# A change to a kernel

A Trainium2 kernel in raw Bass. Each change is traced through the code before it is run; then its result is given, and at the end why.

## The inputs

From the reference program:

~~~python
D_MODEL = 1024
BATCH = 1
SEQ = 1024
DEPTH = 2
CTX_LEN = 256
GRID_W = 64
N_MIXERS = 3
ROPE_BASE = 10000.0
EPS = 1e-6
BLOCK = 128
A_HEADS = 16
A_KV_HEADS = 4
A_GROUP = A_HEADS // A_KV_HEADS
A_HEAD_DIM = D_MODEL // A_HEADS
A_WIDTH = A_HEADS * A_HEAD_DIM
A_KV_WIDTH = A_KV_HEADS * A_HEAD_DIM
A_IN = 2 * A_WIDTH + 2 * A_KV_WIDTH
WINDOW = 128
B_HEADS = 16
B_NOPE = 64
B_ROPE = 32
B_V = 64
B_Q_LORA = D_MODEL // 2
B_KV_LORA = D_MODEL // 4
B_WIDTH = B_HEADS * B_V
B_IN = B_Q_LORA + B_KV_LORA + B_ROPE + B_WIDTH
C_INNER = 2 * D_MODEL
C_HEAD_DIM = 64
C_HEADS = C_INNER // C_HEAD_DIM
C_GROUPS = 4
C_HPG = C_HEADS // C_GROUPS
C_STATE = 128
C_CONV_K = 3
C_CHUNK = 128
C_CONV_DIM = C_INNER + 2 * C_GROUPS * C_STATE
C_IN = C_INNER + C_CONV_DIM + 2 * C_HEADS
DT_MIN = 1e-3
DT_MAX = 1e-1
F32 = jnp.float32
PLE_DIM = 256
RET_HEADS = 4
RET_HEAD_DIM = 128
SB_HEADS = 4
SB_HEAD_DIM = 128
RET_WIDTH = RET_HEADS * RET_HEAD_DIM
SB_WIDTH = SB_HEADS * SB_HEAD_DIM
def setup_inputs(seed=0):
    out = dict(first_inputs(seed))
    for name, value in second_inputs(seed + 1).items():
        if name != "x":
            out[name + "_2"] = value
    return out
def setup_inputs(seed=0):
    import zlib
    import numpy as np
    out = dict(_drawn_inputs(seed))
    spreads = {}
    factors = {'ctx': 3.677,
     'ada_b': 6.358,
     'norm_g': 8.0,
     'a_sink': 8.0,
     'b_q_norm': 8.0,
     'b_w_uq': 3.401,
     'b_kv_norm': 8.0,
     'rwkv_w1_2': 21.515,
     'rwkv_w2_2': 8.0,
     'rwkv_a0_2': 4.103,
     'rwkv_a1_2': 3.935,
     'rwkv_a2_2': 3.957,
     'rwkv_lnx_bias_2': 8.0}
    for name, (base, spread) in spreads.items():
        noise = np.random.default_rng([zlib.crc32(name.encode()), seed]).standard_normal(out[name].shape)
        drawn = base * np.exp(spread * noise) if base else spread * noise
        out[name] = __import__('jax').numpy.asarray(drawn.astype(out[name].dtype))
    for name, factor in factors.items():
        out[name] = (out[name] * factor).astype(out[name].dtype)
    return out
~~~

## The kernel

This version passes the check below. Parts that the changes do not touch are left out, as marked.

~~~python
import math
from contextlib import ExitStack, contextmanager
import numpy as np
import concourse.bass as bass
from concourse import mybir
from concourse.alu_op_type import AluOpType as ALU
F32 = mybir.dt.float32
ACT = mybir.ActivationFunctionType
AX = mybir.AxisListType
P = 128
D = 1024
KD = D // P
CTX_TILES, X_TILES = 2, 8
# ... lines 14 to 94 left out
    def did(self, instruction, signal=None):
# ... lines 96 to 115 left out
    def __init__(self, nc, mem, name, core, x, bank, gain, shift, rows, final=None):
        sem = lambda n: nc.alloc_semaphore(f"{name}_{n}")
        self.core, self.x, self.bank, self.gain, self.shift, self.final = core, x, bank, gain, shift, final
# ... lines 119 to 156 left out
    def __init__(self, nc, mem, name, core, gain, shift, psum, one_row=False, hT=None):
        self.gain, self.shift, self.psum = gain, shift, psum
# ... lines 159 to 209 left out
        self.psum = mem.enter_context(nc.psum_tensor("psum", [P, 8 * BANK], F32))
# ... lines 211 to 224 left out
def thin_product(pe, bank, left, right, done, second_half=None):
# ... lines 226 to 355 left out
        self.core, self.a, self.rows_out = core, a, rows_out
# ... lines 357 to 362 left out
        self.bank, self.col_bank = core.banks(0), core.banks(1)
# ... lines 364 to 422 left out
        core, part = self.core, 2 * KD
# ... lines 424 to 440 left out
def window_qkv(nc, core, a, qT, kT, v, w_q, q_in, x_in, hT, hT_dram, mask, mask_in, sink_rows, sink_in):
    name = "wq"
    NT, H, KV = ALL_TILES, A_HEADS, A_KV * A_DIM
# ... lines 444 to 595 left out
def window_attend(nc, core, a, qT, kT, v, o, mask, mask_in, sink_rows, sink_in, prefetch):
# ... lines 597 to 604 left out
    with ExitStack() as mem:
# ... lines 606 to 611 left out
        (sink_made, s_made, s_read, neg_made, p_made, pT_made, pT_moved, fifth_made, fifth_moved, pv_made, oT_moved,
         over_steps, over_made, back_read) = (nc.alloc_semaphore(f"{name}_{n}") for n in (
             "sink_made", "s_made", "s_read", "neg_made", "p_made", "pT_made", "pT_moved", "fifth_made", "fifth_moved",
             "pv_made", "oT_moved", "over_steps", "over_made", "back_read"))
# ... lines 616 to 623 left out
        with nc.Block() as block:
# ... lines 625 to 628 left out
            def _(act):
# ... lines 630 to 644 left out
                for u in range(U + BACK):
# ... lines 646 to 650 left out
                    if u >= 5 and j == 0 and w < U // 4:
# ... lines 652 to 656 left out
                        act.activation(oT[:, w % 2, :, :], o_bank.rearrange("p (j q) -> p j q", j=4), ACT.Copy).then_inc(oT_moved, 1)
            @block.vector
            def _(dve):
# ... lines 660 to 691 left out
                def normed(u):
# ... lines 693 to 695 left out
                    dve.tensor_tensor(out, fifth_bank[:, 2 * P:3 * P].rearrange("p (b d) -> p b d", b=2),
                                      fan(total[:, t % 2, 2 * p:2 * p + 2], A_DIM), ALU.mult).then_inc(back_read, 1)
# ... lines 698 to 717 left out
            def _(pe):
                def scores(u):
                    t, p = tile(u), pair(u)
                    if u:
                        pe.wait_ge(s_read, 2 * u)
                    runs, at = [], 0
                    for k in tiles(u):
                        if runs and runs[-1][0] + runs[-1][1] == k and at % BANK:
                            runs[-1][1] += 1
                        else:
                            runs.append([k, 1, at])
                        at += P
                    for k, n, at in runs:
                        for b in range(2):
                            rows = slice(b * A_DIM, (b + 1) * A_DIM)
                            last = pe.matmul(s_banks[b][:, at:at + n * P], qT[rows, p, t * P:(t + 1) * P], kT[rows, p // 4, k * P:(k + n) * P],
                                             start=True, stop=True)
                    last.then_inc(s_made, 1)
# ... lines 736 to 743 left out
                def sixth_bank(u):
                    if u >= 2:
                        pe.wait_ge(fifth_moved, sum(fifths[:u - 1]))
                    if u > BACK:
                        pe.wait_ge(back_read, u - BACK)
# ... lines 749 to 751 left out
                    if u >= BACK:
                        n = u - BACK
                        pe.wait_ge(oT_moved, n // 4 + 1)
                        last = pe.transpose(fifth_bank[:, 2 * P:3 * P], oT[:, (n // 4) % 2, n % 4, :], core.ident)
                    last.then_inc(fifth_made, 1)
                def values(u):
                    p = pair(u)
                    pe.wait_ge(pT_moved, 2 * u + 2)
                    if fifths[u]:
                        pe.wait_ge(fifth_moved, sum(fifths[:u + 1]))
                    if u >= 4 and u % 4 == 0:
                        pe.wait_ge(oT_moved, u // 4)
                    for n, k in enumerate(tiles(u)):
                        for b in range(2):
                            rows, g = slice(b * A_DIM, (b + 1) * A_DIM), (p // 4) * 2 + b
                            last = pe.matmul(o_bank[rows, (p % 4) * P:(p % 4 + 1) * P], v[:, k, g * A_DIM:(g + 1) * A_DIM], pT[:, u % 2, b, n, :],
                                             start=(n == 0), stop=(n == len(tiles(u)) - 1))
                    last.then_inc(pv_made, 1)
                for u in range(U + BACK):
                    if u < U:
                        scores(u)
# ... lines 773 to 776 left out
                    if 2 <= u <= U + 1:
                        values(u - 2)
# ... lines 779 to 872 left out
def latent_gate_and_project(nc, core, o, w_gate, w_gate_in, t1, first_in, w_later, hT, hT_dram, w_out, gate_row, final, following):
# ... lines 874 to 876 left out
    with ExitStack() as mem:
# ... lines 878 to 884 left out
        (b22_in, pair1_in, pair2_in, pair3_in, gate_in, wo_in, scaled, t1_made, t2_made, t3_made, t4_made, silu12_made, silu22_made, silu21_made,
         og11_made, og12_made, og22_made, og21_made, ogT_made, ogT_read, x11_made, x12_made, x22_made, x21_made) = (
            nc.alloc_semaphore(f"{name}_{n}") for n in (
# ... lines 888 to 897 left out
        ahead = Ahead(nc, mem, f"{name}_next", core, core.x[:, CTX_TILES, :], core.banks(4, 2), norm_columns[:, :], None, [o[:, n, :] for n in range(2)], final_gain[:, :])
        with nc.Block() as block:
            @block.sync
            def _(sp):
# ... lines 902 to 908 left out
                sp.dma_start(final_gain[:, :], final[0].partition_broadcast(P)).then_inc(ahead.constants_in, 16)
                sp.dma_start(norm_columns[:, :], columns_of(final[1]), allow_slow_non_contiguous=True).then_inc(ahead.constants_in, 16)
# ... lines 911 to 961 left out
            def _(act):
# ... lines 963 to 988 left out
                ahead.act(act, (x12_made, 1))
            @block.vector
            def _(dve):
# ... lines 992 to 1053 left out
                for j in range(PAIRS, J):
                    c11(j)
                    if j == J - 1:
                        ahead.dve_scale(dve, 2)
                        pair(j, nothing, lambda: ahead.dve_columns(dve, (seven.made4, J - 1)), nothing)
# ... lines 1059 to 1061 left out
            def _(pe):
# ... lines 1063 to 1086 left out
                for j in range(J):
# ... lines 1088 to 1098 left out
                    if j == J - 1:
                        ahead.pe_transpose(pe)
# ... lines 1101 to 1111 left out
def window_gate_and_project(nc, core, a, o, w0, w0_in, w_gate, hT, hT_dram, w_out, rows, next_gain, next_shift, following):
# ... lines 1113 to 1120 left out
    with ExitStack() as mem:
# ... lines 1122 to 1128 left out
        (b12_in, b22_in, pair1_in, pair2_in, pair3_in, pair4_in, gate_in, wo_in, wo21_in, wo12_in, t1_made, t2_made, t3_made, t4_made, silu12_made, silu22_made, silu21_made,
         og11_made, og12_made, og22_made, og21_made, ogT_made, ogT_read, times_made, x11_made, x12_made, x22_made, x21_made) = (
            nc.alloc_semaphore(f"{name}_{n}") for n in (
# ... lines 1132 to 1145 left out
        ahead = Ahead(nc, mem, f"{name}_next", core, core.x[:, CTX_TILES, :], core.banks(0, 2), next_gain, next_shift, [o[:, n, :] for n in range(2)])
        with nc.Block() as block:
# ... lines 1148 to 1236 left out
            def _(act):
# ... lines 1238 to 1266 left out
                ahead.act(act, (x12_made, NEXT_PAIR + 1))
            @block.vector
            def _(dve):
# ... lines 1270 to 1319 left out
                for j in range(J):
# ... lines 1321 to 1328 left out
                    if j == J - 1:
                        later.dve_sums(dve, CHUNKS - 1)
                        later.dve_columns(dve)
                        ahead.dve_scale(dve, 0)
# ... lines 1333 to 1346 left out
                    if j == J - 1:
                        dve.wait_ge(later.modulated, 2)
                        ahead.dve_columns(dve, (seven.made4, J - 1))
# ... lines 1350 to 1354 left out
            def _(pe):
# ... lines 1356 to 1387 left out
                for j in range(J):
# ... lines 1389 to 1402 left out
                    if j == J - 1:
                        pe.wait_ge(later.modulated, 2)
                        pe.wait_ge(later.sums_made, len(later.gates))
                        ahead.pe_transpose(pe)
# ... lines 1407 to 1422 left out
def latent_projections(nc, core, a, q_dram, qr_dram, k_dram, kr_dram, v_dram, hT, hT_dram, w_cq, w_cq_in, pair0, pair0_in):
# ... lines 1424 to 1453 left out
    with ExitStack() as mem:
# ... lines 1455 to 1475 left out
        with nc.Block() as block:
# ... lines 1477 to 1701 left out
            def _(pe):
# ... lines 1703 to 1738 left out
                def values(i):
                    at = slice((i % GROUP) * P, (i % GROUP + 1) * P)
                    for half in range(2):
                        bank = free(ring_at[("v", i, half)])
                        for k in range(VB):
                            last = pe.matmul(bank.rearrange("p (h d) -> p h d", h=H // 2), cT[:, group_of(i) % 2, QB + k, at],
                                             w_v[:, k, half * (H // 2):(half + 1) * (H // 2), :],
                                             start=(k == 0), stop=(k == VB - 1))
                        last.then_inc(ring_made, 1)
# ... lines 1748 to 1769 left out
                for s in range(STEPS + 1):
# ... lines 1771 to 1780 left out
                    if s >= 1:
# ... lines 1782 to 1784 left out
                        values(s - 1)
# ... lines 1786 to 1794 left out
def latent_attention(nc, core, q_dram, qr_dram, k_dram, kr_dram, v_dram, o, pair0, prefetch):
# ... lines 1796 to 1805 left out
    with ExitStack() as mem:
# ... lines 1807 to 1815 left out
        kr_in, s_made, top_made, neg_made, p_made, pT_made, o_made, oT_moved, back_made, inverse_made, back_read = (
            nc.alloc_semaphore(f"{name}_{n}") for n in (
                "kr_in", "s_made", "top_made", "neg_made", "p_made", "pT_made", "o_made", "oT_moved", "back_made", "inverse_made", "back_read"))
        s_banks, pT_banks, o_banks = [core.banks(n) for n in range(4)], [core.banks(4 + n) for n in range(TURNS)], [core.banks(7)[:, n * 2 * P:(n + 1) * 2 * P] for n in range(2)]
        slot = lambda g: (g // GROUPS_OF_PAIR) % 2
        tile = lambda g: 2 * (g % GROUPS_OF_PAIR)
        def operands(g):
            s = slot(g)
            if g < GROUPS_OF_PAIR:
                return tuple(pair0[n] for n in ("q", "k", "qr", "kr", "v"))
            return qT[:, s, :], kT[:, s, :], qr[:, s, :], kr[:, :], v[:, s, :, :]
        with nc.Block() as block:
            @block.sync
            def _(sp):
                values_of = v_dram.rearrange("(t p) n -> p t n", p=P)
                def load(p):
                    slot = p % 2
                    done = pair_in[slot]
                    both = lambda t: t[2 * p:2 * p + 2].rearrange("h d t -> (h d) t")
                    sp.dma_start(qT[:, slot, :], both(q_dram)).then_inc(done, 16)
                    sp.dma_start(kT[:, slot, :], both(k_dram)).then_inc(done, 16)
                    for h in range(2):
                        for i in range(2):
                            rows = slice(unit(h, i) * B_ROPE, (unit(h, i) + 1) * B_ROPE)
                            sp.dma_start(qr[rows, slot, :], qr_dram[2 * p + h]).then_inc(done, 16)
                    sp.dma_start(v[:, slot, :, :], values_of[:, :, 2 * p * B_V:(2 * p + 2) * B_V]).then_inc(done, 16)
                load(1)
                for n in range(4):
                    sp.dma_start(kr[n * B_ROPE:(n + 1) * B_ROPE, :], kr_dram).then_inc(kr_in, 16)
                load(2)
                sp.wait_ge(o_made, 2 * GROUPS_OF_PAIR)
                prefetch(sp)
                for p in range(3, PAIRS):
                    sp.wait_ge(o_made, 2 * GROUPS_OF_PAIR * (p - 1))
                    load(p)
            @block.scalar
            def _(act):
                one_table(act)
                def exp(g, j):
                    act.wait_ge(neg_made, 2 * g + j // 2 + 1)
                    act.activation(s_sb[:, g % 2, j, :], s_sb[:, g % 2, j, :], ACT.Exp, bias=negm[:, g % 2, j:j + 1],
                                   accum_out=total[:, g % 2, j:j + 1]).then_inc(p_made, 1)
                def move(g, f):
                    h, at = f // (FILLS // 2), f % (FILLS // 2)
                    act.wait_ge(pT_made, FILLS * g + f + 1)
                    if g and at == 0:
                        act.wait_ge(o_made, 2 * (g - 1) + h + 1)
                    turn = (FILLS * g + f) % TURNS
                    act.activation(pT[:, h, at * BANK:(at + 1) * BANK], pT_banks[turn], ACT.Copy).then_inc(pT_moved[turn], 1)
                exp(0, 0)
                exp(0, 1)
                for g in range(G):
                    move(g, 0)
                    move(g, 1)
                    exp(g, 2)
                    for n in range(2, 5):
                        move(g, n)
                    exp(g, 3)
                    for n in range(5, 8):
                        move(g, n)
                    if g + 1 < G:
                        exp(g + 1, 0)
                    move(g, 8)
                    move(g, 9)
                    if g + 1 < G:
                        exp(g + 1, 1)
            @block.vector
            def _(dve):
                def read_scores(g, c, j):
                    if c == 0 and g >= 2:
                        dve.wait_ge(pT_made, FILLS * (g - 1))
                    dve.wait_ge(s_made, NC * g + c + 1)
                    cols = CHUNKS[c]
                    dve.tensor_scalar(s_sb[:, g % 2, j, cols], s_banks[j][:, 0:cols.stop - cols.start], SCALE, NEG, ALU.mult, ALU.max,
                                      accum_out=smax[:, g % 2, j, c:c + 1]).then_inc(s_read[j % 2], 1)
                def maxima(g, h):
                    rows = slice(2 * h, 2 * h + 2)
                    for i in range(2):
                        dve.wait_ge(s_read[i], 2 * (NC * g + NC - 1) + h + 1)
                    dve.tensor_reduce(top[:, g % 2, rows], smax[:, g % 2, rows, :], mybir.AxisListType.X, ALU.max).then_inc(top_made, 1)
# ... lines 1896 to 1902 stand in the diff
                def normalise(g, h):
                    rows = slice(2 * h, 2 * h + 2)
                    head = 2 * (g // GROUPS_OF_PAIR) + h
# ... lines 1906 to 1927 stand in the diff
                                read_scores(g + 1, 2, unit(h, i))
                            maxima(g + 1, h)
            @block.tensor
            def _(pe):
                def scores(g, c):
                    s, cols, chunk = slot(g), CHUNKS[c], NC * g + c
                    width = cols.stop - cols.start
                    if c == 0 and g and g % GROUPS_OF_PAIR == 0:
                        pe.wait_ge(pair_in[s], LOADS * 16 * (g // (2 * GROUPS_OF_PAIR) + s))
                    q_of, k_of, qr_of, kr_of, _ = operands(g)
                    queries = lambda i: slice((tile(g) + i) * P, (tile(g) + i + 1) * P)
                    for i in range(2):
                        if chunk:
                            pe.wait_ge(s_read[i], 2 * chunk)
                        for h in range(2):
                            rows = slice(h * B_NOPE, (h + 1) * B_NOPE)
                            pe.matmul(s_banks[unit(h, i)][:, 0:width], q_of[rows, queries(i)], k_of[rows, cols], start=True, stop=False)
                    if chunk == NC * GROUPS_OF_PAIR:
                        pe.wait_ge(kr_in, 4 * 16)
                    for h in range(2):
                        for i in range(2):
                            rows = slice(unit(h, i) * B_ROPE, (unit(h, i) + 1) * B_ROPE)
                            last = pe.matmul(s_banks[unit(h, i)][:, 0:width], qr_of[rows, queries(i)], kr_of[rows, cols], start=False, stop=True)
                    last.then_inc(s_made, 1)
                def fill(g, f):
                    pe.wait_ge(p_made, 4 * g + (BLOCKS * f + BLOCKS - 1) // KT + 1)
                    turn, turned = (FILLS * g + f) % TURNS, (FILLS * g + f) // TURNS
                    if turned:
                        pe.wait_ge(pT_moved[turn], turned)
                    for n in range(BLOCKS):
                        j, t = (BLOCKS * f + n) // KT, (BLOCKS * f + n) % KT
                        last = pe.transpose(pT_banks[turn][:, n * P:(n + 1) * P], s_sb[:, g % 2, j, t * P:(t + 1) * P], core.ident)
                    last.then_inc(pT_made, 1)
# ... lines 1961 to 1968 stand in the diff
                            last = pe.matmul(o_banks[h][i * B_V:(i + 1) * B_V, 0:P], v_of[:, t, h * B_V:(h + 1) * B_V],
# ... lines 1970 to 2000 stand in the diff
                        fill(g, 7)
                        fill(g, 8)
                        fill(g, 9)
class StickStart:
    LAST, CHUNK = 4, X_TILES // 2
    def __init__(self, nc, mem, core, o, weights):
        name, W = "sp", R_HEADS * R_DIM
        self.core, self.weights = core, weights
        self.first = mem.enter_context(nc.sbuf_tensor(f"{name}_hT", [P, KD, self.CHUNK * P], F32))[:, :, :]
        self.block = lambda t: self.first[:, :, t * P:(t + 1) * P]
        dead_x = core.x[:, 0:CTX_TILES, :].rearrange("p t (s k n) -> p (t s) k n", s=2, n=P)
        self.rows, self.turned = None, None
        self.first_p1 = o[:, 3, W:]
        self.seven = Seven(nc, mem, f"{name}_seven", [core.banks(n) for n in range(4)], [dead_x[:, n, :, :] for n in range(4)], self.sums)
        self.t2 = core.x[:, CTX_TILES + 6:CTX_TILES + 8, :].rearrange("p t (h n) -> p (t h) n", n=BANK)
        self.t1_made, self.t2_made = (nc.alloc_semaphore(f"{name}_t{n}_made") for n in (1, 2))
        self.hT_in = {t: nc.alloc_semaphore(f"{name}_hT_in{t}") for t in range(X_TILES) if t != self.LAST}
        self.w_v, self.w_g = (weights.at[f"w{n}"][:, :, :] for n in range(2))
    def sums(self, j):
        r = self.rows if j < X_TILES // 2 else self.turned
        return (r[:, j % 2, :] if j else self.first_p1), r[:, 2, :], r[:, 3, :]
    def sp_first(self, sp, hT_dram):
        sp.dma_start(self.block(0), hT_dram[0]).then_inc(self.hT_in[0], 16)
    def pool_s1_s2(self, pool, before, count):
        pool.wait_ge(self.hT_in[0], 16)
        pool.wait_ge(before.made5, count)
        self.seven.pool_s1(pool, 0, self.block(0))
        pool.wait_ge(before.made6, count)
        self.seven.pool_s2(pool, 0, self.core.hT)
    def pool_s4(self, pool, before, count):
        pool.wait_ge(before.made3, count)
        self.seven.pool_s4(pool, 0, self.core.hT)
    def pool_s3(self, pool, before, count):
        pool.wait_ge(before.made7, count)
        self.seven.pool_s3(pool, 0, self.core.hT, self.block(0))
    def act_p1(self, act):
        act.wait_ge(self.seven.made1, 1)
        act.activation(self.first_p1, self.seven.x[0], ACT.Copy).then_inc(self.seven.p1_read, 1)
    def dve_t1(self, dve):
        for n in ("w0", "w1"):
            dve.wait_ge(self.weights.arrived[n], 16)
        b12 = self.w_g[:, 0:HK, :]
        dve.tensor_tensor(b12, b12, self.w_v[:, 0:HK, :], ALU.subtract).then_inc(self.t1_made, 1)
    def dve_t2(self, dve):
        dve.wait_ge(self.t1_made, 1)
        dve.tensor_tensor(self.t2, self.w_g[:, HK:, :], self.w_g[:, 0:HK, :], ALU.subtract).then_inc(self.t2_made, 1)
    def pe_half(self, pe, k0, fresh):
        for k in (k0, k0 + 1):
            last = pe.matmul(self.seven.x[0], self.core.hT[:, k, :], self.w_v[:, k, :], start=fresh and k == k0, stop=k % HK == HK - 1, skip_group_check=True)
        return last
    def pe_1a(self, pe, before, count):
        pe.wait_ge(self.weights.arrived["w0"], 16)
        pe.wait_ge(before.c11_read, count - 1)
        self.pe_half(pe, 0, True)
    def pe_1b(self, pe):
        self.pe_half(pe, 2, False).then_inc(self.seven.made1, 1)
    def pe_2a(self, pe):
        pe.wait_ge(self.seven.p1_read, 1)
        self.pe_half(pe, HK, False)
    def pe_2b(self, pe):
        self.pe_half(pe, HK + 2, False).then_inc(self.seven.made2, 1)
    def pe_5(self, pe, before, count):
        pe.wait_ge(self.t1_made, 1)
        pe.wait_ge(before.c12_read, count)
        self.seven.pe_5(pe, 0, self.w_g[:, 0:HK, :])
def retention(nc, core, a, weights, next_weights, o, hT_dram, x_dram, stick):
    name = "ret"
    H, W, PAIRS = R_HEADS, R_HEADS * R_DIM, X_TILES // 2
    J = 2 * PAIRS
    cd = [float(np.exp(np.float32(P) * np.log(np.float32(1.0 - 2.0 ** (-5.0 - h))))) for h in range(H)]
    with ExitStack() as mem:
        sb = lambda n, shape: mem.enter_context(nc.sbuf_tensor(f"{name}_{n}", shape, F32))
        w_v, w_g, w_q, w_k = (weights.at[f"w{n}"][:, :, :] for n in range(4))
        top, low = (lambda w: w[:, 0:HK, :]), (lambda w: w[:, HK:, :])
        t2, t3, t4 = (sb(f"t{n}", [P, HK, BANK])[:, :, :] for n in (2, 3, 4))
        weights_of = lambda j: (top(w_v), low(w_v), low(w_g), top(w_g)) if j < PAIRS else (top(w_q), low(w_q), low(w_k), top(w_k))
        slots = [core.hT] + [stick.block(n) for n in range(1, 4)]
        pair_set = lambda j: [slots[2 * (j % 2) + n] for n in range(2)]
        table = sb("table", [P, X_TILES, 2, R_DIM])
        final_gain, norm_columns, gn_gain, gn_eps = sb("final_gain", [P, D]), sb("norm_columns", [P, KD]), sb("gn_gain", [P, W]), sb("gn_eps", [P, 1])
# ... lines 2081 to 2092 left out
        (norm_in, final_in, tables_in, gain_in, intra_in, final_steps, final_normed, stat_steps, xn_made, xT_made, hT_made, t1_made, t2_made, t3_made, t4_made,
         silu_made, gated, rot_steps, q_dec_made, k_dec_made, turned, moved, s_made, sT_made, kv_made, out_made, state_made, n_steps, rstd_made, o_made) = (
            nc.alloc_semaphore(f"{name}_{n}") for n in (
                "norm_in", "final_in", "tables_in", "gain_in", "intra_in", "final_steps", "final_normed", "stat_steps", "xn_made", "xT_made", "hT_made", "t1_made", "t2_made", "t3_made", "t4_made",
                "silu_made", "gated", "rot_steps", "q_dec_made", "k_dec_made", "turned", "moved", "s_made", "sT_made", "kv_made", "out_made", "state_made", "n_steps",
                "rstd_made", "o_made"))
# ... lines 2099 to 2101 left out
        bank = lambda n: heads(core.banks(n))
# ... lines 2103 to 2109 left out
        with nc.Block() as block:
# ... lines 2111 to 2146 left out
            def _(pool):
# ... lines 2148 to 2175 left out
                def times(t):
                    pool.wait_ge(n_steps, N_STEPS * (t + 1))
                    pool.tensor_tensor(gate_of(t), flat(on[t % 2]), gate_of(t), ALU.mult).then_inc(o_made, 1)
# ... lines 2179 to 2218 left out
            def _(act):
# ... lines 2220 to 2238 left out
                def values(j):
                    act.wait_ge(seven.made2, j + 1)
                    act.activation(v_of(2 * j), seven.x[j % 2], ACT.Copy).then_inc(seven.c11_read, 1)
# ... lines 2242 to 2259 left out
                values(0)
                final_norm(3)
                norm(2)
                for j in range(PAIRS):
# ... lines 2264 to 2272 left out
                    if j + 1 < PAIRS:
                        values(j + 1)
# ... lines 2275 to 2292 left out
            def _(dve):
# ... lines 2294 to 2395 left out
                def normed(t):
                    dve.wait_ge(rstd_made, t * 2 + 2)
                    if t >= 2:
                        dve.wait_ge(o_made, t - 1)
# ... lines 2400 to 2478 left out
            def _(pe):
# ... lines 2480 to 2498 left out
                def scores(t):
                    pe.wait_ge(moved, 3 * t + 2)
                    for h in range(H):
                        last = pe.matmul(s_bank[:, h, :], kT[:, h, :], qT[:, h, :], start=True, stop=True)
                    last.then_inc(s_made, 1)
# ... lines 2504 to 2532 left out
                for j in range(J):
# ... lines 2534 to 2549 left out
                    if t > 0:
                        scores(t - 1)
# ... lines 2552 to 2571 left out
                    if t >= 0:
                        scores(t)
# ... lines 2574 to 2577 left out
                scores(X_TILES - 1)
# ... lines 2579 to 2731 left out
def stick_breaking(nc, core, a, o, qT, kT, v, room, wT, prefetch, x_dram):
# ... lines 2733 to 2740 left out
    with ExitStack() as mem:
# ... lines 2742 to 2745 left out
        (mask_in, z_made, soft_steps, relu_made, summed, arg_made, w_made, turned, moved, pv_done, o_read) = (
            nc.alloc_semaphore(f"{name}_{n}") for n in (
# ... lines 2748 to 2756 left out
        with nc.Block() as block:
# ... lines 2758 to 2822 left out
            def _(pe):
                pe.wait_ge(mask_in, 16)
                def scores(u):
                    i, h = units[u]
                    if u >= 2:
                        pe.wait_ge(arg_made, u - 1)
                    queries = qT[:, h, i * P:(i + 1) * P]
                    for lo in range(0, width(u), BANK):
                        hi = min(lo + BANK, width(u))
                        pe.matmul(z(u)[:, lo:hi], queries, kT[:, h, lo:hi], start=True, stop=hi < width(u), skip_group_check=True)
                    pe.matmul(z(u)[:, i * P:], core.ident, mask[:, :], start=False, stop=True, skip_group_check=True).then_inc(z_made, 1)
# ... lines 2834 to 2853 left out
                scores(0)
                scores(1)
                for u in range(len(units)):
                    if u + 2 <= LAST:
                        scores(u + 2)
# ... lines 2859 to 2862 left out
def project_and_gate(nc, core, a, name, layer, o_row, weights, other, places, t4, p_rows, pT_all, rows=None, heads_in=None, last=None, final=None, following=None):
# ... lines 2864 to 2867 left out
    with ExitStack() as mem:
# ... lines 2869 to 2876 left out
        (p_in, o_first_in, o_rest_in, turned, turned_read, t1_made, t2_made, t3_made, t4_made, p_turned, p_moved, pp_made, pp_read,
         sig_made, out_made, x11_made, x12_made, x22_made, x21_made) = (
            nc.alloc_semaphore(f"{name}_{n}") for n in (
# ... lines 2880 to 3207 left out
        self.core, self.a, self.raw = core, a, raw
# ... lines 3209 to 3250 left out
        act.activation(self.e2, self.core.banks(4, 2), ACT.Exp, scale=-1.0).then_inc(q["L_moved"], 1)
# ... lines 3252 to 3306 left out
def rwkv_projections(nc, core, a, raw, weights, room, scan):
    name = "rp"
    LO, PAIRS, NT = LORA, X_TILES // 2, X_TILES
# ... lines 3310 to 3724 left out
class LastOutput:
    def __init__(self, nc, mem, core):
# ... lines 3727 to 3733 left out
        self.summed, self.mean_made, self.dev_made, self.dev_squared, self.var_made, self.ln_made, self.rstd_made, self.y_steps, self.y_done = (
            nc.alloc_semaphore(f"last_{n}") for n in ("summed", "mean_made", "dev_made", "dev_squared", "var_made", "ln_made", "rstd_made", "y_steps", "y_done"))
# ... lines 3736 to 3766 left out
def rwkv_scan(nc, core, a, raw, y_dram, scan, last_output, load_weights, heads_in):
    name = "rs"
    NT, H, N, PAIRS, CHUNKS = X_TILES, W_HEADS, W_DIM, W_HEADS // 2, P // W_CHUNK
# ... lines 3770 to 3773 left out
    with ExitStack() as mem:
# ... lines 3775 to 3786 left out
        U, G, HmT, S = sb("U", [P, H, N]), sb("G", [P, H, N]), sb("HmT", [P, CHUNKS, PAIRS, C]), sb("S", [P, PAIRS, N])
# ... lines 3788 to 3839 left out
        with nc.Block() as block:
# ... lines 3841 to 4112 left out
            def _(pe):
# ... lines 4114 to 4259 left out
                for i in range(NT):
                    inverse(i)
                    weigh(i)
                    ahead = i + 1 < NT
                    from_state(i, 0)
                    for n in range(0, 3):
                        turn_rows(i + 1, n) if ahead else None
                    to_state(i, 0)
                    for n in range(3, 6):
                        turn_rows(i + 1, n) if ahead else None
                    from_state(i, 1)
                    if ahead:
# ... lines 4272 to 4278 left out
                    if ahead:
# ... lines 4280 to 4283 left out
def program(nc, a, out):
    with ExitStack() as mem:
        core = Core(nc, mem)
        rows = nc.dram_tensor("modulation_rows", [2, 2, 3 * D], F32, kind="Internal").ap()
        x_tiles, ctx_tiles = (CTX_TILES, X_TILES, 0), (0, CTX_TILES, 1)
        both = ((ctx_tiles, True), (x_tiles, False))
# ... lines 4290 to 4293 left out
        both = ExitStack()
# ... lines 4295 to 4356 left out
        with ExitStack() as layer:
            o = layer.enter_context(nc.sbuf_tensor("even_o", [P, X_TILES, D], F32))
            with ExitStack() as held:
# ... lines 4360 to 4367 left out
                first = Weights(nc, held, "rwkv", {f"{name}{half}": source for n, name in enumerate("rkvg") for half, source in enumerate(halves(name, a["odd_w_in_2"][0, n]).values())},
# ... lines 4369 to 4426 left out
~~~

## The check

Each version is built for the chip and then run in the instruction-level simulator with its race detector on. The run must end, and the outputs must be finite and agree with the reference within bounds. A version can fail by a data race, a semaphore race, a deadlock, NaN or inf, wrong values, a read of memory that it has not written, or a refusal by the build. The simulator fills memory that was never written with NaN and refuses most reads of bytes that still belong to an earlier tile.

## Change 1, to the kernel above

~~~diff
--- before.py
+++ after.py
@@ -1896,7 +1896,7 @@
                     dve.wait_ge(top_made, 2 * g + h + 1)
                     dve.tensor_scalar(negm[:, g % 2, rows], top[:, g % 2, rows], -1.0, None, ALU.mult).then_inc(neg_made, 1)
                 def evacuate(g, h):
-                    dve.wait_ge(o_made, 2 * g + h + 1)
+                    dve.wait_ge(o_made, 2 * g + 2)
                     if g:
                         dve.wait_ge(back_made, 2 * (g - 1) + h + 1)
                     dve.tensor_copy(oT[:, h, :], o_banks[h][:, 0:P]).then_inc(oT_moved, 1)
@@ -1906,22 +1906,22 @@
                     dve.wait_ge(p_made, 4 * g + 2 * h + 2)
                     dve.reciprocal(inverse[:, g % 2, rows], total[:, g % 2, rows]).then_inc(inverse_made, 1)
                     dve.wait_ge(inverse_made, 2 * g + h + 1)
-                    dve.wait_ge(back_made, 2 * g + h + 1)
+                    dve.wait_ge(back_made, 2 * g + 2)
                     dve.tensor_tensor(o[:, tile(g):tile(g) + 2, head * B_V:(head + 1) * B_V], o_banks[h][:, P:2 * P].rearrange("q (i d) -> q i d", i=2),
                                       fan(inverse[:, g % 2, rows], B_V), ALU.mult).then_inc(back_read, 1)
                 for g in range(-1, G + 1):
-                    if g >= 1:
-                        evacuate(g - 1, 0)
-                        normalise(g - 1, 0)
                     if g + 1 < G:
                         for j in (0, 2, 1, 3):
                             read_scores(g + 1, 0, j)
                     if g >= 1:
+                        evacuate(g - 1, 0)
                         evacuate(g - 1, 1)
-                        normalise(g - 1, 1)
                     if g + 1 < G:
                         for j in (0, 2, 1, 3):
                             read_scores(g + 1, 1, j)
+                    if g >= 1:
+                        normalise(g - 1, 0)
+                        normalise(g - 1, 1)
                     if g + 1 < G:
                         for h in range(2):
                             for i in range(2):
@@ -1961,8 +1961,8 @@
                 def values(g, h):
                     for n in range(TURNS):
                         pe.wait_ge(pT_moved[n], (FILLS * g + (h + 1) * FILLS // 2 + TURNS - 1 - n) // TURNS)
-                    if 2 * g + h:
-                        pe.wait_ge(back_read, 2 * g + h)
+                    if g:
+                        pe.wait_ge(back_read, 2 * g)
                     v_of = operands(g)[4]
                     for t in range(KT):
                         for i in range(2):
@@ -1970,31 +1970,30 @@
                                              pT[:, h, i * K + t * P:i * K + (t + 1) * P], start=(t == 0), stop=(t == KT - 1))
                     last.then_inc(o_made, 1)
                 def turn_back(g, h):
-                    pe.wait_ge(oT_moved, 2 * g + h + 1)
+                    pe.wait_ge(oT_moved, 2 * g + 2)
                     pe.transpose(o_banks[h][:, P:2 * P], oT[:, h, :], core.ident).then_inc(back_made, 1)
                 for g in range(-1, G + 1):
                     ahead, here, behind = g + 1 < G, 0 <= g < G, g >= 1
                     if ahead:
                         scores(g + 1, 0)
-                    if behind:
-                        turn_back(g - 1, 0)
                     if here:
                         fill(g, 0)
                         fill(g, 1)
+                        fill(g, 2)
                     if behind:
+                        values(g - 1, 0)
                         values(g - 1, 1)
+                    if ahead:
+                        scores(g + 1, 1)
                     if here:
-                        fill(g, 2)
                         fill(g, 3)
                         fill(g, 4)
                     if behind:
+                        turn_back(g - 1, 0)
                         turn_back(g - 1, 1)
-                    if ahead:
-                        scores(g + 1, 1)
                     if here:
                         fill(g, 5)
                         fill(g, 6)
-                        values(g, 0)
                     if ahead:
                         scores(g + 1, 2)
                     if here:
~~~

### Trace

1. The hunks, in order.
- `evacuate`: the `o_made` wait changes from `2 * g + h + 1` to `2 * g + 2`. It reads bank 7 columns 0:P of `o_banks[h]` and writes `oT[:, h, :]`.
- `normalise`: the `back_made` wait becomes `2 * g + 2`. It reads bank 7, `total` and `inverse`, and writes `o`.
- DVE loop: `evacuate(g-1, 0)` and `evacuate(g-1, 1)` now follow chunk 0 of `read_scores(g+1)`. Both `normalise` calls follow chunk 1.
- `values`: the `back_read` wait goes from `2 * g + h` to `2 * g`.
- `turn_back`: the `oT_moved` wait becomes `2 * g + 2`.
- PE loop: `fill(g, 2)` moves up. `values(g-1, 0)` is deferred one trip and stands just before `values(g-1, 1)`. `scores(g+1, 1)` moves up, both `turn_back(g-1, ·)` follow `fill(g, 4)`, and `values(g, 0)` is removed from trip g.

2. Constants. `FILLS` runs f = 0..9, so it is 10, and a fill covers a 512-column bank, so `BLOCKS` = 4. The 40 blocks of the ten fills make up the four rows j = 0..3 of `j = (4f+n)//KT` exactly, so `KT` = 10. Chunks c = 0, 1, 2 give `NC` = 3. The definition of `TURNS` is left out. `core.banks(4 + n)` with `o_banks` in bank 7 leaves banks 4, 5, 6, so 3 turns is the natural count and no more can fit.

3. Can PE and DVE meet in bank 7? Both `o_banks` halves share it, and the Trainium skill's PSUM page says a collision counts by bank and quadrant, whatever the columns. Take group 0.
- PE runs `values(0,0)` and `values(0,1)`, and `o_made` reaches 2. Only then does `evacuate(0,0)` pass its wait on 2.
- Both evacuations bring `oT_moved` to 2. Only then does `turn_back(0,0)` pass.
- Both transposes bring `back_made` to 2. Only then does `normalise(0,0)` read.
- Both normalises bring `back_read` to 2, and `values(1,0)` waits `back_read >= 2`. `values(1,1)` waits for the same 2, which suffices, because nothing on DVE touches the bank until `o_made` is 4.

The four phases strictly alternate, so the weaker-looking `2 * g` closes.

4. Does `values(g,1)` with `start=True` spoil the result of `values(g,0)`, not yet evacuated? It clears written bits over bank 7, but not data, per the same page. The first group has already issued its `stop` at t = 9 and never accumulates again. The two i halves are on partitions 0:64 and 64:128, which are different quadrants. `turn_back` writes columns P:2P only after both products are copied out. The data survives.

5. PE trip g against the three pT banks. The risk is that `fill(g,2)` now precedes `values(g-1,0)`, while `move(g,0)` waits `o_made >= 2(g-1)+1`.
- Take g = 1. Fills number 10, 11, 12, turns 1, 2, 0, with `turned` = 3, 3, 4.
- Turn 1's third move is fill 7, turn 2's third is fill 8, and turn 0's fourth is fill 9. All are moves of group 0, none of group 1.
- ACT ends trip 0 with `move(0,7)`, `exp(1,0)`, `move(0,8)`, `move(0,9)`, `exp(1,1)`.
- `fill(1,2)` covers blocks 8..11, so it needs `p_made >= 4+1+1 = 6`, which is `exp(1,1)`.

Nothing before that on ACT waits for `values(0,0)`. `fill(1,3)`, number 13, needs `move(1,0)`, and it stands after both `values(0,·)`. With three turns, exactly three fills can precede the values, and three do.

6. Is `pT` overwritten before the deferred `values(g-1,0)` reads it? `move(g,0)` is the first writer of `pT[:, 0]`, and it waits `o_made >= 2(g-1)+1`. `move(g,5)`, first writer of `pT[:, 1]`, waits `2(g-1)+2`. Moves 1..4 and 6..9 follow in ACT's queue. For g = 1 these are 1 and 2, the increments of `values(0,0)` and `values(0,1)`. The `pT_moved` waits of `values` still name group g-1's own fills. Covered.

7. Cycle check for a middle trip, g = 5.
- PE order: `scores(6,0)`, fills 0-2, `values(4,0/1)`, `scores(6,1)`, fills 3-4, `turn_back(4,0/1)`, fills 5-6, `scores(6,2)`, fills 7-9.
- DVE order: `read_scores(6,0,·)`, `evacuate(4,·)`, `read_scores(6,1,·)`, `normalise(4,·)`, `read_scores(6,2,·)`, `maxima(6,·)`.
- `scores(6,0)` needs `s_read >= 36`, from `read_scores(5,2,·)` in the previous DVE trip.
- `values(4,0)` needs `back_read >= 8`, from `normalise(3,·)` in that trip.
- `evacuate(4,·)` needs `o_made` 10, earlier on PE than `scores(6,1)`.
- `scores(6,1)` needs `s_read` 38 from chunk 0, which is ahead of the evacuations.
- `turn_back(4,·)` needs `oT_moved` 10. `normalise(4,·)` needs `back_made` 10, issued before `scores(6,2)`, whose own wait is for chunk 1, ahead of `normalise`.
- `maxima(6,0)` needs chunk 2 from `scores(6,2)`. It feeds `exp(6,0)`, which stands after `move(5,7)`. `fill(5,7)` needs `exp(5,3)`, whose `neg_made` 12 came from the previous DVE trip. `fill(5,8)` and `fill(5,9)` need moves 5 and 6, before `exp(6,0)`.

No cycle.

8. First and last trips. At g = 0 `behind` is false, so fills and scores run alone, and `move(0,0)` and `move(0,5)` have no `o_made` wait because of `if g and at == 0`. At g = G `here` and `ahead` are false. PE runs `values(G-1,0)`, `values(G-1,1)` and both `turn_back`, and DVE runs both evacuations and both normalises. Each of G groups gets two products, so removing the old `values(g, 0)` loses none.

9. Two-slot buffers on DVE and ACT. `normalise(g-1,·)` reads `total[:, (g-1)%2]`, the slot `exp(g+1,·)` rewrites. `exp(g+1,0)` waits `neg_made >= 2(g+1)+1`, made by `maxima(g+1,0)`, which is after both normalises on DVE. Each reciprocal is awaited through `inverse_made`. `read_scores(g+1,0,·)` reuses `s_sb` behind `pT_made >= 10g`, all fills of g-1, which are in PE trip g-1. `oT[:, h]` is rewritten behind `back_made >= 2(g-1)+h+1`. All hold.

10. Loads against the late `values(g-1,0)`. `load(3)` overwrites slot 1 after `o_made >= 16`, counted by `values(7,1)`, the last reader of pair 1's `v`. `prefetch` waits for 8, the last read of `pair0`'s `v`. `scores(12,0)` needs `load(3)` and is in PE trip 11, long after the values of group 7, so the delay of a trip creates no cycle. The counts stay at two per group.

11. Semaphore sources. `o_made` and `back_made` come from PE only, `oT_moved` and `back_read` from DVE only, each awaited as a running count. No operand shape, allocation or engine changes, so the build has nothing new to refuse.

12. Weighing. The riskiest change is deferring `values(g-1,0)` behind `fill(g,2)`. It closes by `pe.wait_ge(pT_moved[turn], turned)` naming only group g-1's moves for three turns, and by `act.wait_ge(o_made, 2 * (g - 1) + h + 1)` guarding `pT`. Bank 7 stays exclusive through the four changed waits. The residual doubt is the unprinted value of `TURNS`: with 2, `fill(g,2)` would need `move(g,0)` and the kernel would deadlock, but the bank layout points to 3. The forecast is a pass.

Verdict before the run: it passes the check (chance of passing: 93 in 100).

### Result

The version passed the check. It also gave the right result on a Trainium2 chip.

## Why change 1 passed

A near version failed with a data race:

~~~text
PsumBankConflict: PSUM bank conflict (core 0): DVE READ(psum) and the earlier PE WRITE(psum) both use PSUM bank 7, partitions 0-31, and nothing orders them: the earlier instruction is PE instruction #3445 and engine DVE is only synchronized with PE instructions through #3434.
Prior Instruction I-11882 :  PE Matmult out=[dt.float32@psum_set+3840:[[4096, 64], [1, 128]]] in=[dt.float32@la_pT_set+3200:[[5120, 128], [1, 128]], dt.float32@first_weights_set+3264:[[4096, 128], [1, 64]]] start_tensor_calc=False stop_tensor_calc=False tile_size=(128, 64) tile_position=(0, 0) 
[cut]
~~~

From that version to this one:

~~~diff
--- before.py
+++ after.py
@@ -1897,5 +1897,5 @@
                     dve.tensor_scalar(negm[:, g % 2, rows], top[:, g % 2, rows], -1.0, None, ALU.mult).then_inc(neg_made, 1)
                 def evacuate(g, h):
-                    dve.wait_ge(o_made, 2 * g + h + 1)
+                    dve.wait_ge(o_made, 2 * g + 2)
                     if g:
                         dve.wait_ge(back_made, 2 * (g - 1) + h + 1)
@@ -1907,5 +1907,5 @@
                     dve.reciprocal(inverse[:, g % 2, rows], total[:, g % 2, rows]).then_inc(inverse_made, 1)
                     dve.wait_ge(inverse_made, 2 * g + h + 1)
-                    dve.wait_ge(back_made, 2 * g + h + 1)
+                    dve.wait_ge(back_made, 2 * g + 2)
                     dve.tensor_tensor(o[:, tile(g):tile(g) + 2, head * B_V:(head + 1) * B_V], o_banks[h][:, P:2 * P].rearrange("q (i d) -> q i d", i=2),
                                       fan(inverse[:, g % 2, rows], B_V), ALU.mult).then_inc(back_read, 1)
@@ -1963,5 +1963,5 @@
                         pe.wait_ge(pT_moved[n], (FILLS * g + (h + 1) * FILLS // 2 + TURNS - 1 - n) // TURNS)
                     if g:
-                        pe.wait_ge(back_read, 2 * (g - 1) + h + 1)
+                        pe.wait_ge(back_read, 2 * g)
                     v_of = operands(g)[4]
                     for t in range(KT):
@@ -1971,5 +1971,5 @@
                     last.then_inc(o_made, 1)
                 def turn_back(g, h):
-                    pe.wait_ge(oT_moved, 2 * g + h + 1)
+                    pe.wait_ge(oT_moved, 2 * g + 2)
                     pe.transpose(o_banks[h][:, P:2 * P], oT[:, h, :], core.ident).then_inc(back_made, 1)
                 for g in range(-1, G + 1):
~~~

The easiest place to break is PSUM bank 7. `o_banks` puts both heads there, products in columns 0:P and turned results in P:2P. PE writes it and DVE reads it, and different columns do not separate them: the message and the Trainium skill's PSUM page both count a conflict by bank and partitions or quadrant.

This version alternates whole phases. `dve.wait_ge(o_made, 2 * g + 2)` holds both copies until both products finish. `turn_back` waits for both copies, `normalise` for both transposes, and `values` for `back_read` at `2 * g`, both earlier reads.

In the near version `evacuate(g, 0)` waited only for `2 * g + 1`, while `values(g, 1)` followed directly on PE. The message's PE write at 3840 is 3584 + 256, so it is `o_banks[1][:, 0:P]`. Its pT offset 3200 is 2560 + 640, so h = 1, i = 0, t = 5: the eleventh matmul of that product. 3445 − 3434 = 11 fits the wait having covered only the end of `values(g, 0)`. The DVE reader is likely `evacuate(g, 0)`; the message does not name its line. The other three waits close the same overlap in the later phases; none of them was run loosened alone.

The trace in hindsight. The forecast was right. Step 3 decided it: it took bank and quadrant, not columns, as the unit and followed all four waits through group 0. Recounted: turns 1, 2, 0 with `turned` 3, 3, 4 in step 5, waits 36, 38, 8, 10 and 12 in step 7, and 8 and 16 in step 10. Steps 2, 5, 7 and 12 rest on the unprinted `TURNS`, taken as 3 from the bank layout. The pass excludes 2, which would deadlock at `fill(g, 2)` as step 12 says. `KT` = 10 in step 2 was inferred too; the message's offset 640 at i = 0 is five tiles of 128, which agrees with it without fixing it. Step 10 used the unprinted `GROUPS_OF_PAIR` as 4.

To carry over. When a reorder puts two products of PE back to back in one PSUM bank that DVE also reads, check that each wait at a change of phase counts both products, copies, transposes or reads, even where the columns are disjoint.
